# A change to a kernel

A Trainium2 kernel in raw Bass. Each change is traced through the code before it is run; then its result is given, and at the end why.

## The inputs

From the reference program:

~~~python
D_MODEL = 1024
BATCH = 1
SEQ = 2048
DEPTH = 1
D_MIX = D_MODEL
D_POOL = D_MIX // 2
D_SGU = D_MIX - D_POOL
POOL_WINDOWS = (2, 4, 8, 16)
N_POOL_GROUPS = len(POOL_WINDOWS)
POOL_GROUP = D_POOL // N_POOL_GROUPS
N_SGU_HEADS = 4
SGU_HEAD = D_SGU // N_SGU_HEADS
CHUNK = 128
SPLITS = (D_POOL, 2 * D_POOL, 2 * D_POOL + D_SGU, 2 * D_POOL + 2 * D_SGU)
D_IN_PROJ = 2 * D_POOL + 3 * D_SGU
DEEPNORM_ALPHA = (2.0 * DEPTH) ** 0.25
DEEPNORM_BETA = (8.0 * DEPTH) ** -0.25
LN_EPS = 1e-5
kernel_name = "hybrid_pool_sgu_deepnorm_adaln"
_drawn_inputs = setup_inputs
def setup_inputs(seed: int = 0) -> dict:
    key = jax.random.key(seed)
    ks = jax.random.split(key, 16)
    f32 = jnp.float32
    x = jax.random.normal(ks[0], (BATCH, SEQ, D_MODEL), f32)
    c = jax.random.normal(ks[1], (BATCH, D_MODEL), f32)
    w_ada = jax.random.normal(ks[2], (DEPTH, D_MODEL, 3 * D_MODEL), f32) * (0.5 * D_MODEL ** -0.5)
    b_ada = jax.random.normal(ks[3], (DEPTH, 3 * D_MODEL), f32) * 0.02
    w_in = jax.random.normal(ks[4], (DEPTH, D_MODEL, D_IN_PROJ), f32) * D_MODEL ** -0.5
    w_pool = jax.random.normal(ks[5], (DEPTH, N_POOL_GROUPS, POOL_GROUP, POOL_GROUP), f32) * POOL_GROUP ** -0.5
    pool_scale = 1.0 + 0.1 * jax.random.normal(ks[6], (DEPTH, D_POOL), f32)
    sgu_ln_g = 1.0 + 0.1 * jax.random.normal(ks[7], (DEPTH, N_SGU_HEADS, SGU_HEAD), f32)
    sgu_ln_b = 0.02 * jax.random.normal(ks[8], (DEPTH, N_SGU_HEADS, SGU_HEAD), f32)
    w_sgu = jax.random.normal(ks[9], (DEPTH, N_SGU_HEADS, CHUNK, CHUNK), f32) * CHUNK ** -0.5
    b_sgu = 1.0 + 0.1 * jax.random.normal(ks[10], (DEPTH, N_SGU_HEADS, CHUNK), f32)
    w_out = jax.random.normal(ks[11], (DEPTH, D_MIX, D_MODEL), f32) * (D_MIX ** -0.5 * DEEPNORM_BETA)
    ln_g = 1.0 + 0.1 * jax.random.normal(ks[12], (DEPTH, D_MODEL), f32)
    ln_b = 0.02 * jax.random.normal(ks[13], (DEPTH, D_MODEL), f32)
    return {"x": x, "c": c, "w_ada": w_ada, "b_ada": b_ada, "w_in": w_in,
            "w_pool": w_pool, "pool_scale": pool_scale, "sgu_ln_g": sgu_ln_g,
            "sgu_ln_b": sgu_ln_b, "w_sgu": w_sgu, "b_sgu": b_sgu, "w_out": w_out,
            "ln_g": ln_g, "ln_b": ln_b}
def setup_inputs(seed=0):
    import zlib
    import numpy as np
    out = dict(_drawn_inputs(seed))
    spreads = {}
    factors = {'b_ada': 8.0,
     'pool_scale': 8.0,
     'sgu_ln_g': 8.0,
     'sgu_ln_b': 64.0,
     'b_sgu': 8.0,
     'ln_b': 2.772}
    for name, (base, spread) in spreads.items():
        noise = np.random.default_rng([zlib.crc32(name.encode()), seed]).standard_normal(out[name].shape)
        drawn = base * np.exp(spread * noise) if base else spread * noise
        out[name] = __import__('jax').numpy.asarray(drawn.astype(out[name].dtype))
    for name, factor in factors.items():
        out[name] = (out[name] * factor).astype(out[name].dtype)
    return out
~~~

## The kernel

This version passes the check below. Parts that the changes do not touch are left out, as marked.

~~~python
from contextlib import ExitStack
import concourse.bass as bass
from concourse import mybir
ALU = mybir.AluOpType
ACT = mybir.ActivationFunctionType
F32 = mybir.dt.float32
F32R = mybir.dt.float32r
P = 128
T = 512
TILES = T // P
G = 4
WINDOWS = (2, 4, 8, 16)
# ... lines 13 to 21 left out
MOD_COLS = 16
POOL_AFTER = (7, 10, 14, 18)
SGU_AFTER = (8, 10, 14, 17)
MIX_IN = (9, 11, 15, 19)
YS_IN = (10, 12, 16, 20)
FIRST_POOL_AFTER = (8, 11, 14, 18)
FIRST_SGU_AFTER = (10, 11, 14, 17)
FIRST_MIX_IN = (11, 12, 15, 19)
FIRST_YS_IN = (11, 12, 16, 20)
EARLY = (0, 4, 5, 6, 1, 2, 3, 7)
EARLY_CHANNEL = (4, 5, 6)
EARLY_LANDING = {0: 2, 4: 0, 5: 1, 6: 3, 1: 2, 2: 0, 3: 1, 7: 3}
FIRST_LOOP = 8
LAST_SPLITS_IN = {18: (20,), 19: (21, 22), 20: (23, 24, 25, 26, 27)}
LAST_ORDER = ((0, 0, (0, 1, 2)), (1, 0, (0, 1, 2)), (0, 0, (3,)), (1, 0, (3,)), (0, 1, (0, 1, 2, 3)),
              (1, 1, (0, 1, 2, 3)), (2, 0, (0, 1, 2, 3)), (2, 1, (0, 1, 2, 3)), (3, 0, (0, 1, 2, 3)))
LAST_DONE = ((0, 0), (1, 0), (0, 1), (1, 1), (2, 0), (2, 1), (3, 0), (3, 1), (3, 2))
# ... lines 39 to 52 stand in the diff
        self.sem, self.per_chunk, self.n = sem, per_chunk, per_chunk
    def begin(self, chunk):
        assert self.n == self.per_chunk
        self.chunk, self.n = chunk, 0
    def then(self, eng, instruction):
        self.n += 1
        instruction.then_inc(self.sem, 1)
        eng.wait_ge(self.sem, self.chunk * self.per_chunk + self.n)
def hybrid_layer(nc, x, x_channels, w_units, mod_units, vectors, b_gate, ln_g, ln_b, b_sgu, w_pool, w_sgu, out):
    D = x.shape[1]
    KT = D // P
    HALF = D // 2
    CHUNKS = x.shape[0] // T
    ALPHA = 2.0 ** 0.25
    assert D == 1024 and KT == 8 and CHUNKS >= 3 and UNITS % S_SLOTS == 0
    x_tiles = x.rearrange("(c j p) d -> c j p d", j=TILES, p=P)
    out_tiles = out.rearrange("(c j p) d -> c j p d", j=TILES, p=P)
    token_rows = nc.dram_tensor("token_rows", [2, T], F32).ap()
    with ExitStack() as ctx:
        def sb(name, shape, dt=F32):
            return ctx.enter_context(nc.sbuf_tensor(name, shape, dt))
        def sem(name):
            return ctx.enter_context(nc.semaphore(name))
        hH, hL = sb("h_high", [P, KT, T], F32R), sb("h_low", [P, KT, T], F32R)
        yH, yL = sb("y_high", [P, KT, T], F32R), sb("y_low", [P, KT, T], F32R)
        wF = sb("w_float", [P, F_SLOTS, 1024])
        wH, wL = sb("w_high", [P, S_SLOTS, 1024], F32R), sb("w_low", [P, S_SLOTS, 1024], F32R)
# ... lines 80 to 82 left out
        gv = sb("v_gelu", [P, TILES, T])
        wS, mS = sb("w_spare", [P, 1024]), sb("mod_spare", [P, 2, 1024])
        meanB, rstdB = sb("x_mean_rows", [P, T])[:, :], sb("x_rstd_rows", [P, T])[:, :]
# ... lines 86 to 89 left out
        X = sb("xa", [P, HALO + T])
        S = [sb("sum_a", [P, HALO + T]), sb("sum_b", [P, HALO + T])]
        hF = [s[:, HALO:] for s in S]
        halo = sb("xa_halo", [P, G, HALO])
        pH, pL = sb("pooled_high", [P, T], F32R), sb("pooled_low", [P, T], F32R)
        tanh = sb("tanh", [P, T])
        sga, sgb = sb("gate_a", [P, T]), sb("gate_b", [P, T])
        ug = sb("u_gelu", [P, T])
        mixed = sb("mixed", [P, T])
        yP = sb("y_pool", [P, T])
# ... lines 100 to 102 left out
        csilu = sb("c_silu", [P, KT])
# ... lines 104 to 115 left out
        macc = gv
# ... lines 117 to 119 left out
        xT = xn.rearrange("p j d -> p (j d)").rearrange("p (k t) -> p k t", t=T)
        wpF, bsguB, wsN = sgb, mixed, yP
        bgate_row = wS[0:1, :]
        A = ctx.enter_context(nc.psum_tensor("bank_a", [P, 4, T], F32))
        B = ctx.enter_context(nc.psum_tensor("bank_b", [P, 4, T], F32))
# ... lines 125 to 131 left out
        wsgu_landed, bgate_landed = sem("wsgu_landed"), sem("b_gate_landed")
        const_ready, ident_zero, mask_ready = sem("const_ready"), sem("ident_zero"), sem("mask_ready")
        x_rstd, v_rstd, z_rstd = sem("x_rstd_ready"), sem("v_rstd_ready"), sem("z_rstd_ready")
        w_high, w_low = sem("w_high_ready"), sem("w_low_ready")
# ... lines 136 to 138 left out
        mod_multiplied, mod_used = sem("mod_unit_used_by_tensor"), sem("mod_unit_used_by_vector")
        gate_added = sem("gate_unit_added")
        mod_summed, mod_ready = sem("mod_summed"), sem("mod_ready")
# ... lines 142 to 150 left out
        x_stats, x_ready, x_turned = sem("x_stats_ready"), sem("x_norm_ready"), sem("x_turned")
        h_high, h_low, h_full = sem("h_high_ready"), sem("h_low_ready"), sem("h_float_ready")
        x_last = sem("x_norm_ready_by_vector")
        v_gelu, v_stats, v_norm = sem("v_gelu_ready"), sem("v_stats_ready"), sem("v_norm_ready")
# ... lines 155 to 169 left out
        def wait(eng, s, value):
            if not isinstance(value, int) or value > 0:
                eng.wait_ge(s, value)
# ... lines 173 to 177 left out
        def places(first):
            if first:
# ... lines 180 to 189 left out
        def mod_column(k):
            return k + 1 if k < SINGLE else 3 + k // 2
        def w_of(c, n):
            if isinstance(c, int) and c == 0 and n in EARLY:
# ... lines 194 to 197 left out
        def m_slot(m):
            n = m_sem(m)
            return z[:, n, :] if n < TILES else (lngB[:, :], lnbB[:, :], mS[:, 0, :], mS[:, 1, :])[n - TILES]
# ... lines 201 to 205 left out
        def _(sp):
            def load_w(c, n):
                wait(sp, w_low, c * UNITS + n - F_SLOTS + 1)
                sp.dma_start(wF[:, n % F_SLOTS, :], w_units[n % UNITS]).then_inc(w_landed[n % F_SLOTS], 16)
            def load_m(m):
                before = m - M_SLOTS
                if before in PE_MODS:
                    sp.wait_ge(mod_multiplied, PE_MODS.index(before) + 1)
                elif before >= 0:
                    sp.wait_ge(mod_used, DVE_MODS.index(before) + 1)
                sp.dma_start(m_slot(m), mod_units[m]).then_inc(m_landed[m_sem(m)], 16)
            sp.dma_start(vec_rows[:, :], vectors).then_inc(vec_landed, 16)
            def load_early(unit):
                i = EARLY_LANDING[unit]
                held = [u for u in EARLY[:EARLY.index(unit)] if EARLY_LANDING[u] == i]
                if held:
# ... lines 222 to 229 stand in the diff
            load_m(3)
            load_early(4)
            load_m(4)
            load_m(5)
            load_early(5)
            load_early(6)
            load_m(6)
            load_m(7)
            load_early(1)
            for m in range(8, 12):
                load_m(m)
            load_early(2)
            sp.dma_start(wsN[:, :].rearrange("p (h s) -> p h s", h=G),
                         w_sgu.rearrange("h t s -> t h s")).then_inc(wsgu_landed, 16)
            sp.dma_start(wpF[:, :].rearrange("p (g d) -> p g d", g=G),
                         w_pool.rearrange("g c d -> c g d")).then_inc(small_landed, 16)
            sp.dma_start(bsguB[:, :], b_sgu.broadcast_to([P, G * P])).then_inc(small_landed, 16)
            for m in range(12, MOD_COLS):
# ... lines 248 to 255 stand in the diff
                        load_w(c, n + 2 * AHEAD)
                    if last and 6 <= n < 6 + 4:
                        sp.wait_ge(h_high, CHUNKS * KT)
                        sp.dma_start(xn[:, n - 6, :], w_units[IN_UNITS + 4 + n - 6]).then_inc(last_landed[n - 6], 16)
                    if first and n == 14:
# ... lines 261 to 272 stand in the diff
                        sp.dma_start(out_tiles[c - 1, j], z[:, j, :]).then_inc(z_stored[j], 16)
                    if not last and 6 <= n < 6 + TILES:
                        j = n - 6
                        sp.wait_ge(h_high, (c + 1) * KT)
                        sp.dma_start(xn[:, j, :], x_tiles[c + 1, j]).then_inc(xn_landed[j], 16)
                    if not last and n == 16:
                        sp.wait_ge(x_rstd, (c + 2) * TILES)
                        sp.dma_start(token_rows[0].rearrange("(j p) -> p j", p=P), xmv[:, :, 0],
                                     allow_slow_non_contiguous=True)\
                            .then_inc(rows_stored, 16)
                        sp.dma_start(token_rows[1].rearrange("(j p) -> p j", p=P), xrs[:, :],
                                     allow_slow_non_contiguous=True)\
                            .then_inc(rows_stored, 16)
                        for i in range(TILES):
                            sp.dma_start(xT[:, 2 * i:2 * i + 2, :], x_channels[c + 1][:, 2 * i:2 * i + 2, :])\
                                .then_inc(xT_landed[i], 16)
                    if not last and n == 17:
                        sp.wait_ge(rows_stored, (c + 1) * 32)
                        for r, rows in enumerate((meanB, rstdB)):
                            sp.dma_start(rows, token_rows[r:r + 1, :].broadcast_to([P, T]))\
                                .then_inc(token_rows_landed, 16)
                    if 17 <= n < 17 + TILES:
                        j = n - 17
                        if first:
                            sp.wait_ge(gate_added, GATE_UNITS + 1)
                            sp.wait_ge(gate_summed, 2)
                        else:
                            sp.wait_ge(z_stored[j], c * 16)
                        sp.dma_start(z[:, j, :], x_tiles[c, j]).then_inc(z_landed[j], 16)
            run_chunks(sp, chunk)
            for j in range(TILES - 1):
                sp.wait_ge(z_ready, (CHUNKS - 1) * TILES + j + 1)
                sp.dma_start(out_tiles[CHUNKS - 1, j], z[:, j, :]).then_inc(z_stored[j], 16)
            for half in range(2):
                cut = slice(half * HALF, (half + 1) * HALF)
                sp.wait_ge(tail_halves, half + 1)
                sp.dma_start(out_tiles[CHUNKS - 1, TILES - 1][:, cut], z[:, TILES - 1, cut])\
                    .then_inc(z_stored[TILES - 1], 16)
            for j in range(TILES):
                sp.wait_ge(z_stored[j], (CHUNKS + (j == TILES - 1)) * 16)
        @block.gpsimd
        def _(pool):
# ... lines 315 to 342 left out
            def chunk(c, first, last):
                if not first:
# ... lines 345 to 356 left out
        def _(act):
            def early_high(unit):
                i = EARLY_LANDING[unit]
                nth = sum(1 for u in EARLY[:EARLY.index(unit) + 1] if EARLY_LANDING[u] == i)
                act.wait_ge(early_landed[i], nth * 16)
                nc.scalar.activation(early_w(unit)[0], early_float(unit), ACT.Copy).then_inc(w_high, 1)
            def split_high(c, n):
                wait(act, unit_done, c * UNITS + n - S_SLOTS + 1)
                before = sum(1 for u in EARLY if EARLY_LANDING[u] == n % F_SLOTS) - len(EARLY) // F_SLOTS
                act.wait_ge(w_landed[n % F_SLOTS], (c * (UNITS // F_SLOTS) + n // F_SLOTS + 1 + before) * 16)
                nc.scalar.activation(wH[:, n % S_SLOTS, :], wF[:, n % F_SLOTS, :], ACT.Copy).then_inc(w_high, 1)
            def h_evacuate(c, k):
                shift, scale = modc[:, k // 2, k % 2:k % 2 + 1], modc[:, k // 2, 2 + k % 2:3 + k % 2]
                if isinstance(c, int) and c == 0:
                    act.wait_ge(x_turned, k + 1)
                    act.wait_ge(mod_ready, mod_column(k))
                    wait(act, h_low, k - 1)
                    bank = B[:, early_bank(k), :]
                    nc.scalar.activation(hH[:, k, :], bank, ACT.Identity, bias=shift, scale=scale).then_inc(h_high, 1)
                    nc.scalar.activation(hF[k % 2], bank, ACT.Identity, bias=shift, scale=scale).then_inc(h_full, 1)
                else:
# ... lines 378 to 381 left out
                    nc.scalar.activation(hH[:, k, :], xT[:, k, :], ACT.Identity, bias=shift, scale=scale)\
                        .then_inc(h_high, 1)
            act.wait_ge(vec_turned, 1)
            nc.scalar.activation(cols[:, :], B[:, 3, 0:V_ROWS], ACT.Copy).then_inc(vec_ready, 1)
            act.wait_ge(vec_ready, 1)
            nc.scalar.activation(ctanh[:, :], cols[:, V_C:V_C + KT], ACT.Tanh, scale=0.5).then_inc(c_tanh, 1)
            for j in range(TILES - 1):
                act.wait_ge(x_offset, j + 1)
                nc.scalar.activation(xn[:, j, :], xn[:, j, :], ACT.Identity, bias=xoff[:, j:j + 1],
                                     scale=xrs[:, j:j + 1]).then_inc(x_ready, 1)
# ... lines 392 to 412 left out
            nc.scalar.activation(wt[:, :], B[:, 3, :], ACT.Copy).then_inc(wt_ready, 1)
# ... lines 414 to 417 left out
            nc.scalar.activation(X[:, HALO:], B[:, 0, :], ACT.Copy).then_inc(xa_copied, 1)
            split_high(0, FIRST_LOOP)
            act.wait_ge(unit_done, V_UNITS + 2)
            nc.scalar.activation(tanh[:, :], B[:, 1, :], ACT.Tanh, scale=0.5).then_inc(ga_tanh, 1)
            act.wait_ge(unit_done, V_UNITS + 3)
            nc.scalar.activation(ug[:, :], B[:, 2, :], ACT.Gelu).then_inc(u_gelu, 1)
# ... lines 424 to 426 left out
            def chunk(c, first, last):
                pool_after, sgu_after, mix_in, ys_in = places(first)
                for n in range(FIRST_LOOP if first else 0, IN_UNITS + 1 if last else UNITS):
# ... lines 430 to 436 left out
                    if n > V_UNITS and g < G:
                        act.wait_ge(unit_done, c * UNITS + n)
                        if step == 0:
                            wait(act, pooled, c * G + g)
                            nc.scalar.activation(X[:, HALO:], B[:, 0, :], ACT.Copy).then_inc(xa_copied, 1)
                        if step == 1:
                            wait(act, gb_gated, c * G + g)
                            nc.scalar.activation(tanh[:, :], B[:, 1, :], ACT.Tanh, scale=0.5).then_inc(ga_tanh, 1)
                            act.wait_ge(pooled, c * G + g + 1)
                            nc.scalar.activation(pH[:, :], S[(g + 1) % 2][:, HALO:], ACT.Copy).then_inc(p_high, 1)
                        if step == 2:
                            wait(act, ys_mixed, c * G + g)
                            nc.scalar.activation(ug[:, :], B[:, 2, :], ACT.Gelu).then_inc(u_gelu, 1)
                        if step == 3:
                            act.wait_ge(ga_gated, c * G + g + 1)
                            nc.scalar.activation(tanh[:, :], B[:, 3, :], ACT.Tanh, scale=0.5).then_inc(gb_tanh, 1)
# ... lines 453 to 467 left out
                    if first and n == IN_UNITS - 1:
                        act.wait_ge(gate_summed, 2)
                        for half, bank in enumerate((A[:, 0, :], B[:, 0, :])):
# ... lines 471 to 477 left out
        def _(dve):
            vec = nc.vector
            def early_low(unit):
                dve.wait_ge(w_high, EARLY.index(unit) + 1)
                high, low = early_w(unit)
                vec.tensor_tensor(low, early_float(unit), high.bitcast(F32), ALU.subtract).then_inc(w_low, 1)
            def split_low(c, n):
                dve.wait_ge(w_high, c * UNITS + n + 1)
                vec.tensor_tensor(wL[:, n % S_SLOTS, :], wF[:, n % F_SLOTS, :],
                                  wH[:, n % S_SLOTS, :].bitcast(F32), ALU.subtract).then_inc(w_low, 1)
            def h_split(c, k):
                dve.wait_ge(h_high, c * KT + k + 1)
                if isinstance(c, int) and c == 0:
                    dve.wait_ge(h_full, k + 1)
                vec.tensor_tensor(hL[:, k, :], hF[k % 2], hH[:, k, :].bitcast(F32), ALU.subtract).then_inc(h_low, 1)
# ... lines 493 to 498 left out
            def x_stats_of(c, j):
                dve.wait_ge(xn_landed[j], (c + 1) * 16)
                for h in range(2):
                    last = vec.bn_stats(xst[:, j, h, :], xn[:, j, h * HALF:(h + 1) * HALF])
                aggregate(x_steps, [xmv[:, j, :]], [xst[:, j, :, :].rearrange("p a b -> p (a b)")], last)
                vec.tensor_scalar(xve[:, j:j + 1], xmv[:, j, 1:2], EPS, None, ALU.add).then_inc(x_stats, 1)
            def x_normalise(c, k):
                dve.wait_ge(token_rows_landed, c * 32)
                dve.wait_ge(xT_landed[k // 2], c * 16)
                vec.tensor_tensor(xT[:, k, :], xT[:, k, :], meanB, ALU.subtract).then_inc(x_centred, 1)
                dve.wait_ge(x_centred, (c - 1) * KT + k + 1)
                vec.tensor_tensor(xT[:, k, :], xT[:, k, :], rstdB, ALU.mult).then_inc(xT_ready, 1)
            def mod_sum(m):
                m_wait(dve, m)
                if m < 2 * SINGLE:
# ... lines 514 to 520 stand in the diff
                        ins = vec.tensor_scalar(acc, rows, c_col, None, ALU.mult)
                    else:
                        ins = vec.scalar_tensor_tensor(out=acc, in0=rows, scalar=c_col, in1=acc,
                                                       op0=ALU.mult, op1=ALU.add)
                    if a < 1024 // wide - 1:
                        setup.then(dve, ins)
                ins.then_inc(mod_used, 1)
                dve.wait_ge(mod_used, DVE_MODS.index(m) + 1)
            setup.begin(0)
            x_steps.begin(0)
            dve.wait_ge(vec_ready, 1)
            dve.wait_ge(c_tanh, 1)
            setup.then(dve, vec.scalar_tensor_tensor(out=csilu[:, :], in0=ctanh[:, :], scalar=1.0,
                                                     in1=cols[:, V_C:V_C + KT], op0=ALU.add, op1=ALU.mult))
            vec.tensor_scalar(csilu[:, :], csilu[:, :], 0.5, None, ALU.mult).then_inc(c_ready, 1)
# ... lines 536 to 541 left out
            def mod_cols_of(i):
                if i == 0:
                    dve.wait_ge(mod_multiplied, 2)
                else:
                    dve.wait_ge(mod_summed, i)
                q, ks = (i // 2, slice(i % 2, i % 2 + 1)) if i < SINGLE else (i - 2, slice(0, 2))
                bias = cols[:, V_SHIFT:V_SHIFT + 2 * KT].rearrange("p (s k) -> p s k", s=2)[:, :, 2 * q:2 * q + 2]
                sums = B[:, 3, :].rearrange("p (s k r) -> p s k r", s=2, k=2)[:, :, :, 0]
                vec.tensor_tensor(modc[:, q, :].rearrange("p (s k) -> p s k", s=2)[:, :, ks], sums[:, :, ks],
                                  bias[:, :, ks], ALU.add).then_inc(mod_ready, 1)
            dve.wait_ge(x_rstd, TILES)
            vec.tensor_scalar(xn[:, TILES - 1, :], xn[:, TILES - 1, :], xmv[:, TILES - 1, 0:1],
                              xrs[:, TILES - 1:TILES], ALU.subtract, ALU.mult).then_inc(x_last, 1)
            mod_cols_of(0)
            early_low(0)
            mod_sum(3)
            h_split(0, 0)
            mod_cols_of(1)
            early_low(4)
            h_split(0, 1)
# ... lines 562 to 591 stand in the diff
                if k == 0:
                    ins = vec.tensor_scalar(gateB[:, :], rows, csilu[:, k:k + 1], None, ALU.mult)
                else:
                    dve.wait_ge(gate_added, k)
                    ins = vec.scalar_tensor_tensor(out=gateB[:, :], in0=rows, scalar=csilu[:, k:k + 1],
                                                   in1=gateB[:, :], op0=ALU.mult, op1=ALU.add)
                ins.then_inc(gate_added, 1)
            def gate_bias():
                dve.wait_ge(bgate_landed, 16)
                dve.wait_ge(gate_added, GATE_UNITS)
                vec.tensor_tensor(gateB[0:1, :], gateB[0:1, :], bgate_row, ALU.add).then_inc(gate_added, 1)
            def small_weights():
                dve.wait_ge(small_high, 2)
# ... lines 605 to 613 stand in the diff
                for h in range(G):
                    cut = slice(h * P, (h + 1) * P)
                    last = vec.scalar_tensor_tensor(out=E[:, h, :], in0=B[:, 3, cut], scalar=halfc[:, 2 * G + h:2 * G + h + 1],
                                                    in1=bsguB[:, cut], op0=ALU.mult, op1=ALU.add)
                last.then_inc(e_ready, 1)
            def pooling(c, g, first):
                w = WINDOWS[g]
                if g == 0 and first:
                    dve.wait_ge(const_ready, 4 + HALO)
                wait(dve, p_low, c * G + g)
                wait(dve, h_low, (c + 1) * KT)
                dve.wait_ge(xa_copied, c * G + g + 1)
                pool_steps.then(dve, vec.tensor_copy(X[:, 0:HALO], halo[:, g, :]))
                src = X
                for level in range(g + 1):
# ... lines 629 to 631 left out
                    pool_steps.then(dve, vec.tensor_tensor(dst[:, lo:], src[:, lo:],
                                                           src[:, lo - shift:HALO + T - shift], ALU.add))
                    src = dst
                dst = S[(g + 1) % 2]
                vec.tensor_copy(halo[:, g, :], X[:, T:])
                mean = vec.scalar_tensor_tensor(out=dst[:, HALO:], in0=src[:, HALO:], scalar=1.0 / w,
                                                in1=X[:, HALO:], op0=ALU.mult, op1=ALU.subtract)
                if first:
# ... lines 640 to 648 left out
            def gate(tanh_ready, gated, out_t, bank, value):
                dve.wait_ge(tanh_ready, value)
                vec.scalar_tensor_tensor(out=out_t[:, :], in0=tanh[:, :], scalar=1.0, in1=B[:, bank, :],
                                         op0=ALU.add, op1=ALU.mult).then_inc(gated, 1)
            def y_pool(c, g):
                dve.wait_ge(pool_done, c * G + g + 1)
                wait(dve, yp_low, c * G + g)
# ... lines 656 to 658 left out
            def sgu_sum(c, g, first):
                dve.wait_ge(sgu_done, c * G + g + 1)
                wait(dve, ys_low, c * G + g)
                if first and g == 0:
# ... lines 663 to 666 left out
                addend = E[:, g:g + 1, :].broadcast_to([P, TILES, P])
# ... lines 668 to 722 left out
            def chunk(c, first, last):
                for steps in (pool_steps, v_steps, z_steps[0]):
                    steps.begin(c)
                if not first:
# ... lines 727 to 729 left out
                pool_after, sgu_after, mix_in, ys_in = places(first)
                if first:
                    first_branches(c)
                for n in range(FIRST_LOOP if first else 0, IN_UNITS + 1 if last else UNITS):
                    if not (last and n in LAST_SPLITS_IN):
                        split_low(c, n + AHEAD)
                    if not first and n < TILES + 1:
                        if n < TILES:
                            if n == 0:
                                dve.wait_ge(unit_done, c * UNITS)
                            z_half(c - 1, n, 1, B, TILES + n)
# ... lines 741 to 747 left out
                    if n > V_UNITS and g < G:
                        if step == 0:
                            pooling(c, g, first)
                        if step == 1:
                            pooled_low(c, g)
                            wait(dve, yp_ready, c * G + g)
                            gate(ga_tanh, ga_gated, sga, 1, c * G + g + 1)
                        if step == 3:
                            if first and g == 0:
                                dve.wait_ge(small_low, 1)
                            wait(dve, ys_ready, c * G + g)
                            gate(gb_tanh, gb_gated, sgb, 3, c * G + g + 1)
                    for g in range(G):
                        if n == pool_after[g] + 1:
                            y_pool(c, g)
                        if n == sgu_after[g] + 1:
                            sgu_sum(c, g, first)
# ... lines 765 to 777 left out
                                split_low(c, unit)
                            else:
                                i = unit - IN_UNITS - 4
                                dve.wait_ge(last_high, i + 1)
                                vec.tensor_tensor(lastL[:, i, :], xn[:, i, :], lastH[:, i, :].bitcast(F32),
                                                  ALU.subtract).then_inc(last_low, 1)
                    if n == V_UNITS + 1:
                        v_norm_of(c, 1)
                        v_stats_of(c, 2)
                        v_stats_of(c, 3)
                        v_norm_of(c, 2)
                        v_norm_of(c, 3)
                    if not last and n in X_CENTRE_IN:
                        for k in X_CENTRE_IN[n]:
# ... lines 792 to 801 stand in the diff
                    if n >= IN_UNITS + 4:
                        j = n - IN_UNITS - 4
                        if j == 0:
                            if first:
                                dve.wait_ge(gate_ready, 2)
                                dve.wait_ge(rows_landed, 32)
                            dve.wait_ge(unit_done, c * UNITS + IN_UNITS + 4)
                        z_half(c, j, 0, A, j)
            run_chunks(dve, chunk)
            z_steps[1].begin(CHUNKS - 1)
            tail_steps.begin(0)
            for nth, (j, half) in enumerate(LAST_DONE[:-3]):
                dve.wait_ge(last_done, nth + 1)
                z_half(CHUNKS - 1, j, half, (A, B)[half], nth)
# ... lines 816 to 819 left out
            for nth in range(len(LAST_DONE) - 3, len(LAST_DONE)):
# ... lines 821 to 823 left out
                bank = (A[:, j, :], B[:, j, 0:QUARTER], A[:, 0, 0:QUARTER])[piece]
# ... lines 825 to 840 left out
        def _(pe):
            mm = nc.tensor.matmul
            def product(bank, wh, wl, mh, ml, start, stop, passes=(0, 1, 2)):
                for n in passes:
                    last = mm(bank, wl if n == 2 else wh, ml if n == 1 else mh, start=start and n == 0,
                              stop=stop and n == 2)
                return last
            def token_unit(w, q, tiles, banks, actH, actL, j_order=range(TILES), parts=(0, 1), passes=(0, 1, 2)):
                for j in j_order:
                    cut = slice(j * P, (j + 1) * P)
                    for a in parts:
                        k, row = tiles[a], slice(a * T, (a + 1) * T)
# ... lines 853 to 858 left out
                    last = product(bank, w[0][:, cut], w[1][:, cut], hH[:, k, :], hL[:, k, :],
                                   start=(k == 0), stop=(k == KT - 1))
                return last
            def turn(k, j):
                return nc.tensor.transpose(B[:, early_bank(k), j * P:(j + 1) * P], xn[:, j, k * P:(k + 1) * P], ident[:, :])
            def turn_x(k):
                if k == 2 or k > 4 and k % 2:
                    pe.wait_ge(h_full, k)
                else:
                    pe.wait_ge(mod_ready, mod_column(k))
                for j in range(TILES):
                    last = turn(k, j)
                last.then_inc(x_turned, 1)
            def mod_own(m):
# ... lines 873 to 880 stand in the diff
                        c_col = csilu[:, 4 * (m % 2) + a:4 * (m % 2) + a + 1]
                        last = mm(B[:, 3, at:at + P], m_slot(m)[:, col:col + P], c_col.broadcast_to([P, P]),
                                  start=(m % 2 == 0 and a == 0 and s == 0), stop=(m == 1 and a == 3),
                                  skip_group_check=True)
                last.then_inc(mod_multiplied, 1)
            def mod_column_of(k):
                wait(pe, mod_ready, k)
                pe.wait_ge(mod_used, DVE_MODS.index(2 * k + 1) + 1)
                for s in range(2):
                    at, col = (2 * s + k % 2) * P, (k % 2) * 2 * P + s * P
                    last = mm(B[:, 3, at:at + P], macc[:, k // 2, col:col + P], ones[:, :],
                              start=(2 * k not in PE_MODS and s == 0), stop=True, skip_group_check=True)
                last.then_inc(mod_summed, 1)
            def mod_columns(q):
                pe.wait_ge(h_full, 2 * q)
# ... lines 896 to 902 stand in the diff
                    mm(A[:, 0, 0:P], ident[:, :], ones[:, :], start=True, stop=True)
            def turn_w_sgu():
                pe.wait_ge(mask_ready, 1)
                pe.wait_ge(h_full, KT)
                for h in range(G):
                    last = nc.tensor.transpose(B[:, 3, h * P:(h + 1) * P], wsN[:, h * P:(h + 1) * P], ident[:, :])
                last.then_inc(wt_turned, 1)
            def sgu_bias():
                pe.wait_ge(wt_ready, 1)
                mm(B[:, 3, :], ones[:, :], wt[:, :], start=True, stop=True).then_inc(e_done, 1)
            def pool_product(c, g):
                pe.wait_ge(p_low, c * G + g + 1)
                pe.wait_ge(v_gelu, (c + 1) * TILES)
                wait(pe, yp_ready, c * G + g - 1)
                product(A[:, g % 2, :], wpH[:, g, :], wpL[:, g, :], pH[:, :], pL[:, :],
                        start=True, stop=True).then_inc(pool_done, 1)
            def sgu_product(c, h):
                pe.wait_ge(v_norm, (c + 1) * TILES)
                wait(pe, ys_summed, c * G + h - 1)
                cut = slice(h * P, (h + 1) * P)
                for j in range(TILES):
                    last = mm(A[:, 2 + h % 2, j * P:(j + 1) * P], gv[:, j, cut], wt[:, cut],
                              start=True, stop=True)
                last.then_inc(sgu_done, 1)
            def early_v(k, passes):
                q = k // 2
                return token_unit(early_w(q), q, (2 * q, 2 * q + 1), A, hH, hL, parts=(k % 2,), passes=passes)
            def early_channel(unit, ks):
                pe.wait_ge(w_low, EARLY.index(unit) + 1)
                pe.wait_ge(h_low, ks[-1] + 1)
                return channel_unit(early_w(unit), B[:, unit - V_UNITS, :], ks)
            def early_high_passes(k):
                pe.wait_ge(h_high, k + 1)
                pe.wait_ge(w_low, EARLY.index(k // 2) + 1)
                early_v(k, (0, 1))
            def early_low_pass(k):
                pe.wait_ge(h_low, k + 1)
                return early_v(k, (2,))
            xa, ga, u = EARLY_CHANNEL
            pe.wait_ge(vec_landed, 16)
            pe.wait_ge(const_ready, 4)
            nc.tensor.transpose(B[:, 3, 0:V_ROWS], vec_rows[:, :], ident[0:V_ROWS, 0:V_ROWS]).then_inc(vec_turned, 1)
            warm(WARM_UP[0])
            pe.wait_ge(x_ready, 1)
# ... lines 947 to 991 stand in the diff
            early_low_pass(4)
            early_channel(xa, (4,))
            early_channel(ga, (4,))
            early_channel(u, (4,))
            early_high_passes(5)
            early_low_pass(5).then_inc(unit_done, 1)
            mod_columns(3)
            early_channel(xa, (5,))
            turn_x(6)
            early_channel(ga, (5,))
            early_channel(u, (5,))
            early_high_passes(6)
            turn_x(7)
            early_low_pass(6)
            early_channel(xa, (6,))
            early_channel(ga, (6,))
            early_channel(u, (6,))
            early_high_passes(7)
            turn_w_sgu()
            early_low_pass(7).then_inc(unit_done, 1)
            early_channel(xa, (7,)).then_inc(unit_done, 1)
            sgu_bias()
            early_channel(ga, (7,)).then_inc(unit_done, 1)
            early_channel(u, (7,)).then_inc(unit_done, 1)
            banks_of_group = ((0, xa_copied), (1, ga_gated), (2, u_gelu), (3, gb_gated))
            def last_block(j, half, i, bank, lo=0, hi=T):
# ... lines 1018 to 1020 left out
                for a, k in enumerate((i, G + i)):
                    row = slice(a * T + lo, a * T + hi)
# ... lines 1023 to 1025 left out
            def last_products(c):
                pe.wait_ge(yp_ready, (c + 1) * G)
                pe.wait_ge(ys_summed, (c + 1) * G)
                for j, half, parts in LAST_ORDER:
# ... lines 1030 to 1032 left out
                    for i in parts:
                        if half == 0 and j == 0:
                            pe.wait_ge(yp_low, c * G + i + 1)
                            pe.wait_ge(ys_low, c * G + i + 1)
                            pe.wait_ge(w_low, c * UNITS + IN_UNITS + i + 1)
                        if half == 1 and j == 0:
                            pe.wait_ge(last_low, i + 1)
                        done = last_block(j, half, i, (A, B)[half][:, j, :])
# ... lines 1041 to 1043 left out
                for lo, bank in ((0, B[:, TILES - 1, 0:QUARTER]), (QUARTER, A[:, 0, 0:QUARTER])):
# ... lines 1045 to 1047 left out
            def chunk(c, first, last):
                pool_after, sgu_after, _, _ = places(first)
                for n in range(V_UNITS + len(EARLY_CHANNEL) if first else 0, IN_UNITS if last else UNITS):
                    w = w_of(c, n)
                    pe.wait_ge(w_low, c * UNITS + n + 1)
                    if n < V_UNITS:
                        if n == 0:
                            wait(pe, z_added, c * 2 * TILES - TILES)
                        pe.wait_ge(h_low, c * KT + 2 * n + 2)
                        token_unit(w, n, (2 * n, 2 * n + 1), A, hH, hL).then_inc(unit_done, 1)
                    elif n < IN_UNITS:
# ... lines 1059 to 1061 left out
                        elif first:
# ... lines 1063 to 1065 left out
                        channel_unit(w, B[:, bank, :]).then_inc(unit_done, 1)
                        if n in pool_after:
                            if first and n == pool_after[0]:
# ... lines 1069 to 1072 left out
                        if first and n == IN_UNITS - 2:
                            pe.wait_ge(gate_added, GATE_UNITS + 1)
                            pe.wait_ge(yp_ready, G - 1)
                            pe.wait_ge(xa_copied, G)
                            for half, bank in enumerate((A[:, 0, :], B[:, 0, :])):
                                cut = slice(half * HALF, (half + 1) * HALF)
                                mm(bank, ones[:, :], gateB[:, cut], start=True, stop=True).then_inc(gate_summed, 1)
                    else:
                        half, q = (n - IN_UNITS) // 4, (n - IN_UNITS) % 4
                        if first and n == IN_UNITS:
# ... lines 1083 to 1092 left out
                        token_unit(w, q, (q, G + q), A if half == 0 else B, yH, yL).then_inc(unit_done, 1)
# ... lines 1094 to 1097 left out
def kernel(x, c, w_ada, b_ada, w_in, w_pool, pool_scale, sgu_ln_g, sgu_ln_b, w_sgu, b_sgu, w_out, ln_g, ln_b):
# ... lines 1099 to 1109 left out
    units = [by_rows(wi[2 * q:2 * q + 2, :, col_v:col_v + T]) for q in range(V_UNITS)]
    for g in range(G):
        units += [by_rows(wi[:, :, col + g * P:col + (g + 1) * P]) for col in (col_xa, col_ga, col_u, col_gb)]
# ... lines 1113 to 1116 left out
    for k in range(SINGLE):
        one = wa[:, :, 0:2, k * P:(k + 1) * P].reshape(kt, P, 2 * P)
        mods += [by_rows(one[4 * r:4 * r + 4]) for r in range(2)]
    for q in range(SINGLE // 2, 4):
        pair = wa[:, :, 0:2, 2 * q * P:2 * (q + 1) * P].reshape(kt, P, T)
# ... lines 1122 to 1126 left out
    arrays = {
        "x": x[0],
        "x_channels": x[0].T.reshape(kt, P, -1, T).transpose(2, 1, 0, 3),
# ... lines 1130 to 1132 left out
        "b_gate": b_ada[:, 2 * d:],
# ... lines 1134 to 1147 left out
~~~

## The check

Each version is built for the chip and then run in the instruction-level simulator with its race detector on. The run must end, and the outputs must be finite and agree with the reference within bounds. A version can fail by a data race, a semaphore race, a deadlock, NaN or inf, wrong values, a read of memory that it has not written, or a refusal by the build. The simulator fills memory that was never written with NaN and refuses most reads of bytes that still belong to an earlier tile.

## Change 1, to the kernel above

~~~diff
--- before.py
+++ after.py
@@ -39,14 +39,12 @@
 QUARTER = 256
 X_STATS_IN = {10: 0, 11: 1, 14: 2, 15: 3}
 X_CENTRE_IN = {19: (0, 1), 20: (2, 3), 21: (4, 5), 22: (6, 7)}
-GATE_LOADS_IN = {4: (20, 21), 5: (22, 23)}
-GATE_SUMS_IN = {8: 4, 9: 5, 12: 6, 13: 7}
 M_SLOTS = 8
 GATE_UNITS = 8
 SINGLE = 4
-PE_MODS = (0, 1, 2, 4)
+PE_MODS = (0, 1, 2, 4, 8)
 DVE_MODS = tuple(m for m in range(MOD_COLS) if m not in PE_MODS)
-WARM_UP = (18, 14)
+WARM_UP = (18, 6)
 V_C, V_SHIFT, V_SCALE, V_PS, V_LG, V_LB, V_ROWS = 0, 8, 16, 24, 28, 32, 36
 class Steps:
     def __init__(self, sem, per_chunk):
@@ -222,8 +220,9 @@
                     sp.wait_ge(w_low, EARLY.index(held[-1]) + 1)
                 sp.dma_start(early_float(unit), w_units[unit]).then_inc(early_landed[i], 16)
             for j in range(TILES):
+                if j == TILES - 1:
+                    load_m(0)
                 sp.dma_start(xn[:, j, :], x_tiles[0, j]).then_inc(xn_landed[j], 16)
-            load_m(0)
             load_m(1)
             load_early(0)
             load_m(2)
@@ -248,8 +247,10 @@
                 load_m(m)
             load_early(3)
             load_early(7)
-            for m in range(MOD_COLS, MOD_COLS + 4):
+            for m in range(MOD_COLS, MOD_COLS + GATE_UNITS):
                 load_m(m)
+            sp.wait_ge(w_low, len(EARLY))
+            sp.dma_start(bgate_row, b_gate).then_inc(bgate_landed, 16)
             def chunk(c, first, last):
                 for n in range(V_UNITS if first else 0, UNITS):
                     if n + 2 * AHEAD < IN_UNITS + 4 or not last:
@@ -261,12 +262,6 @@
                         sp.wait_ge(gate_added, 6)
                         sp.dma_start(lngB[:, :], ln_g.broadcast_to([P, D])).then_inc(rows_landed, 16)
                         sp.dma_start(lnbB[:, :], ln_b.broadcast_to([P, D])).then_inc(rows_landed, 16)
-                    if first and n in GATE_LOADS_IN:
-                        for m in GATE_LOADS_IN[n]:
-                            load_m(m)
-                    if first and n == 6:
-                        sp.wait_ge(w_low, len(EARLY))
-                        sp.dma_start(bgate_row, b_gate).then_inc(bgate_landed, 16)
                     if not first and 2 <= n < 2 + TILES:
                         j = n - 2
                         sp.wait_ge(z_ready, (c - 1) * TILES + j + 1)
@@ -514,7 +509,8 @@
                     k, fresh = m // 2, m % 2 == 0 or m - 1 in PE_MODS
                     acc, wide, first_col = macc[:, k // 2, (k % 2) * 2 * P:(k % 2 + 1) * 2 * P], 2 * P, 4 * (m % 2)
                 else:
-                    fresh, acc, wide, first_col = m % 4 == 0, macc[:, m // 4, :], T, 2 * (m % 4)
+                    fresh, acc = m % 4 == 0 or m - 1 in PE_MODS, macc[:, m // 4, :]
+                    wide, first_col = T, 2 * (m % 4)
                 for a in range(1024 // wide):
                     rows, c_col = m_slot(m)[:, a * wide:(a + 1) * wide], csilu[:, first_col + a:first_col + a + 1]
                     if fresh and a == 0:
@@ -562,30 +558,26 @@
             mod_sum(5)
             early_low(5)
             mod_cols_of(2)
+            early_low(6)
             mod_sum(6)
             h_split(0, 2)
-            early_low(6)
+            early_low(1)
             mod_sum(7)
-            early_low(1)
+            mod_sum(9)
             mod_cols_of(3)
-            mod_sum(8)
-            mod_sum(9)
+            mod_sum(10)
             h_split(0, 3)
-            mod_sum(10)
             mod_sum(11)
-            mod_cols_of(4)
             early_low(2)
             mod_sum(12)
+            mod_cols_of(4)
             mod_sum(13)
             h_split(0, 4)
+            mod_sum(14)
             h_split(0, 5)
-            mod_sum(14)
             mod_sum(15)
-            mod_cols_of(5)
             early_low(3)
-            h_split(0, 6)
             early_low(7)
-            h_split(0, 7)
             def gate_sum(k):
                 m_wait(dve, MOD_COLS + k)
                 rows = m_slot(MOD_COLS + k)
@@ -605,9 +597,17 @@
                 vec.tensor_tensor(wpL[:, :, :].rearrange("p g d -> p (g d)"), wpF[:, :],
                                   wpH[:, :, :].rearrange("p g d -> p (g d)").bitcast(F32), ALU.subtract)\
                     .then_inc(small_low, 1)
+            gate_sum(0)
+            mod_cols_of(5)
+            gate_sum(1)
             small_weights()
-            for k in range(GATE_UNITS // 2):
+            h_split(0, 6)
+            for k in range(2, 5):
                 gate_sum(k)
+            h_split(0, 7)
+            for k in range(5, GATE_UNITS):
+                gate_sum(k)
+            gate_bias()
             def sgu_bias():
                 dve.wait_ge(e_done, 1)
                 dve.wait_ge(small_high, 1)
@@ -792,10 +792,6 @@
                             x_normalise(c + 1, k)
                     if not last and n in X_STATS_IN:
                         x_stats_of(c + 1, X_STATS_IN[n])
-                    if first and n in GATE_SUMS_IN:
-                        gate_sum(GATE_SUMS_IN[n])
-                        if GATE_SUMS_IN[n] == GATE_UNITS - 1:
-                            gate_bias()
                     if not last and IN_UNITS <= n < IN_UNITS + 4:
                         for k in range(2 * (n - IN_UNITS), 2 * (n - IN_UNITS) + 2):
                             h_split(c + 1, k)
@@ -873,8 +869,21 @@
                 k = m // 2
                 pe.wait_ge(vec_ready, 1)
                 pe.wait_ge(c_ready, 1)
-                wait(pe, mod_ready, k)
+                if m < 2 * SINGLE:
+                    wait(pe, mod_ready, k)
+                else:
+                    pe.wait_ge(h_full, m // 2)
                 m_wait(pe, m)
+                if m >= 2 * SINGLE:
+                    for a in range(2):
+                        for i in range(4):
+                            col = a * T + i * P
+                            c_col = csilu[:, 2 * (m % 4) + a:2 * (m % 4) + a + 1]
+                            last = mm(B[:, 3, i * P:(i + 1) * P], m_slot(m)[:, col:col + P],
+                                      c_col.broadcast_to([P, P]), start=(m % 4 == 0 and a == 0 and i == 0), stop=False,
+                                      skip_group_check=True)
+                    last.then_inc(mod_multiplied, 1)
+                    return
                 for a in range(4):
                     for s in range(2):
                         at, col = (2 * s + k % 2) * P, (2 * a + s) * P
@@ -896,7 +905,7 @@
                 pe.wait_ge(mod_used, DVE_MODS.index(4 * q + 3) + 1)
                 for i in range(4):
                     last = mm(B[:, 3, i * P:(i + 1) * P], macc[:, q, i * P:(i + 1) * P], ones[:, :],
-                              start=(i == 0), stop=True, skip_group_check=True)
+                              start=(4 * q not in PE_MODS and i == 0), stop=True, skip_group_check=True)
                 last.then_inc(mod_summed, 1)
             def warm(n):
                 for _ in range(n):
@@ -947,45 +956,44 @@
             turn(0, 0)
             turn(1, 0)
             warm(WARM_UP[1])
+            pe.wait_ge(x_ready, 2)
+            turn(0, 1)
+            turn(1, 1)
             mod_own(0)
-            for j in (1, 2):
-                pe.wait_ge(x_ready, j + 1)
-                turn(0, j)
-                turn(1, j)
+            pe.wait_ge(x_ready, 3)
+            turn(0, 2)
+            turn(1, 2)
             mod_own(1)
             pe.wait_ge(x_last, 1)
             turn(0, TILES - 1).then_inc(x_turned, 1)
             turn(1, TILES - 1).then_inc(x_turned, 1)
-            pe.wait_ge(h_high, 1)
-            pe.wait_ge(w_high, 1)
-            early_v(0, (0,))
             mod_own(2)
+            early_high_passes(0)
             mod_column_of(1)
-            pe.wait_ge(w_low, 1)
-            early_v(0, (1,))
             early_low_pass(0)
             early_high_passes(1)
             turn_x(2)
             early_low_pass(1).then_inc(unit_done, 1)
-            early_channel(xa, (0, 1))
             mod_own(4)
             mod_column_of(2)
+            early_channel(xa, (0, 1))
             early_channel(ga, (0, 1))
             pe.wait_ge(h_full, 3)
             early_channel(u, (0, 1))
+            early_channel(xa, (2,))
+            early_channel(ga, (2,))
             early_high_passes(2)
-            early_channel(xa, (2,))
             mod_column_of(3)
-            early_channel(ga, (2,))
+            early_low_pass(2)
             turn_x(3)
-            early_low_pass(2)
             early_channel(u, (2,))
             early_high_passes(3)
+            mod_own(8)
             early_low_pass(3).then_inc(unit_done, 1)
+            early_channel(xa, (3,))
             mod_columns(2)
-            early_channel(xa, (3,))
+            early_channel(ga, (3,))
             turn_x(4)
-            early_channel(ga, (3,))
             early_channel(u, (3,))
             early_high_passes(4)
             turn_x(5)
~~~

### Trace

1. Hunks in order.
 - Constants: gate load/sum tables go; `PE_MODS` gains 8; `WARM_UP` becomes (18, 6).
 - SP: `load_m(0)` goes before the last `xn` tile; `load_m(16..23)` and `bgate_row` go ahead of the loop, and their loop copies go.
 - `mod_sum`: `fresh` also when m-1 is in `PE_MODS` for m >= 8.
 - DVE: `mod_sum(8)` goes; the set-up, gate sums and `gate_bias` are reordered and leave the loop.
 - PE: `mod_own` gains a form for m >= 8 (bank B3); the `start` of `mod_columns` is conditional; set-up reordered.

2. Index lists. `DVE_MODS` becomes 3,5,6,7,9,10,11,12,13,14,15. DVE calls `mod_sum` in that order, so `mod_used` ends at 11. PE calls `mod_own` as 0,1,2,4,8, matching `PE_MODS.index`; `mod_multiplied` ends at 5. `mod_columns(2)` waits for index(11)+1 = 7 and `mod_columns(3)` for 11. `mod_column_of(1..3)` wait for 1, 2, 4. All are reachable and in order.

3. Does the new `mod_own(8)` compute what `mod_sum(8)` did? The old form used rows `a*T` with column `2*(m%4)+a`. The new one takes `m_slot(8)[:, a*T+i*P : +P]` against `csilu[:, a]`, into B3 columns `i*P`. Contracting over partitions gives the sum that `ones` took from `macc`. For m=9, `fresh` is true, so `macc[:, 2, :]` is overwritten rather than read unwritten; 10 and 11 add. The value is complete.

4. Accumulation bits in B3. The first matmul (a=0, i=0) has `start` and clears the bank's bits. By the Trainium skill's PSUM page, a later matmul without it overwrites where the bit is clear and adds where set: i=1..3 at a=0 overwrite, a=1 adds. `mod_columns(2)` has `start=(4 * q not in PE_MODS and i == 0)`, False for q=2, so it adds. For q=3, 12 is not in `PE_MODS`, so it starts afresh. Between the two B3 groups PE issues `early_low_pass(3)` (bank A) and `early_channel(xa, (3,))` (B0), so no other start clears B3.

5. Is B3 free when `mod_own(8)` writes? It waits for `h_full` >= 4, whose fourth increment is the second read in `h_evacuate(0, 3)`. That waited for `mod_ready` >= 4, hence `mod_cols_of(3)` has read B3; and if `early_bank(3)` is B3, its two reads by ACT are also over. The next reader, `mod_cols_of(4)`, waits for `mod_summed` 4, and `turn_x(4)` waits for `mod_ready` 5. No race there. The operand shapes (128 columns, broadcast moving column) are those of the other branch.

6. Slots for `load_m`. m=16 replaces 8: waits for `mod_multiplied` 5. m=17..23 replace 9..15: `mod_used` 5..11. These come from `mod_own(8)` and `mod_sum(9..15)`, none of which needs a later SP load. m=12 waits for `mod_multiplied` 4, and 13..15 for `mod_used` 2..4. The unit loads of the loop are now behind `mod_used` 11 and `w_low` 8, but no set-up instruction printed needs loop loads. `lngB` is refilled after `gate_added` 6, when gate units 4 and 5, in slots 4 and 5, are consumed.

7. `bgate_row` is `wS[0:1, :]`; its DMA keeps `wait_ge(w_low, len(EARLY))`. `gate_bias` waits for `bgate_landed` and `gate_added` 8, giving 9, which PE waits for as `GATE_UNITS + 1`. Each `gate_sum(k)` for k > 0 waits for `gate_added` k. The chain stays ordered.

8. PE against DVE at the start. `mod_own(2)` waits for `mod_ready` 1, met by `mod_cols_of(0)` after `mod_multiplied` 2. `early_high_passes(0)` then needs `w_low` 1 and `h_high` 1; DVE issues `early_low(0)` next. `mod_column_of(1)` needs `mod_sum(3)`, which follows. `mod_cols_of(1)` then meets `mod_summed` 1. `early_low_pass(1)` needs `h_split(0, 1)`, reached after `early_low(4)`. No cycle.

9. Middle. `mod_column_of(2)` needs `mod_sum(5)`; `mod_cols_of(2)` follows `early_low(5)`, and PE's `ga` unit needing `w_low` 3 comes later than `mod_column_of(2)`. `u` needs `w_low` 4 (`early_low(6)`). `xa (2)` needs `h_low` 3, and `early_high_passes(2)` needs `w_low` 5. DVE gives all these before it stops at `mod_cols_of(3)`, which needs `mod_column_of(3)` and thus `mod_sum(7)`, already issued. Then `turn_x(3)`, `h_evacuate(0, 3)`, `mod_own(8)`. `early_low_pass(3)` needs `h_split(0, 3)`, which follows `mod_sum(10)`. `mod_columns(2)` needs `mod_sum(11)`, before `mod_cols_of(4)`.

10. Could a moved DVE wait meet ACT the wrong way round? `early_low(2)` now precedes `mod_cols_of(4)`, and `early_low(3)`, `early_low(7)` precede `mod_cols_of(5)`. If ACT issues `h_evacuate(0, 4)` ahead of `early_high(2)`, or `h_evacuate(0, 6)` ahead of `early_high(3)` or `early_high(7)`, there is a cycle through `mod_ready`. The order on ACT lies in the left-out lines 392 to 412, so this is neither shown nor excluded. `early_low(6)` ahead of `h_split(0, 2)` and `early_low(1)` right behind it are safe: an `h_evacuate(0, 2)` before them needs only `mod_ready` 3 and `h_low` 1, both earlier, and the old code already had `early_low(1)` before `mod_cols_of(3)`.

11. `small_weights` now precedes `h_split(0, 6)`; it waits for `small_high` 2 from ACT. If ACT first does `h_evacuate(0, 7)`, that needs `x_turned` 8, `mod_ready` 6, `h_low` 6. `turn_x(7)` stands before `early_low_pass(6)`, so `h_low` 7 is not needed. If the increments came after the `wt` copy, which needs `turn_w_sgu` behind `early_low_pass(6)`, it would close a cycle; that place is left out too.

12. End of the set-up. `mod_columns(3)` needs `h_full` 6 and `mod_used` 11; `mod_sum(15)` comes before `mod_cols_of(5)`. `gate_sum(0)` ahead of it needs m=16, freed by `mod_own(8)`. `h_split(0, 6)` follows `h_evacuate(0, 6)` with `mod_ready` 6 given; gate sums 2..4 need only loaded units. `h_split(0, 7)` needs `turn_x(7)`, which waits for `h_full` 7, not for `h_low` 7. Closed.

13. PE early reorder: `turn(0, 1)` and `turn(1, 1)` wait for `x_ready` 2, tile 2 for 3, the last for `x_last`; all four tiles precede the `x_turned` increments. `warm(6)` still writes only A0, before `early_v`. The `xa` and `ga` units keep `h_low` 2, and `u` its `h_full` 3. `Steps.then` for `setup` has one fewer use; its count is checked only in `begin`, called once before.

14. Weighing. The riskiest new access is `mod_own(8)` into shared B3; it is closed by `pe.wait_ge(h_full, m // 2)` and by the conditional `start`. The remaining risk is a deadlock decided by the unprinted ACT order of steps 10 and 11. Printed lines show no fault, so a pass is forecast with that reservation.

Verdict before the run: it passes the check (chance of passing: 72 in 100).

### Result

The version passed the check. It also gave the right result on a Trainium2 chip.

## Why change 1 passed

A near version read memory that it had not written, or went out of bounds:

~~~text
RuntimeError: Attempt to read data for sbuf tensor v_gelu (id: 18) accessed memory that's uninitialized
~~~

From that version to this one:

~~~diff
--- before.py
+++ after.py
@@ -510,5 +510,6 @@
                     acc, wide, first_col = macc[:, k // 2, (k % 2) * 2 * P:(k % 2 + 1) * 2 * P], 2 * P, 4 * (m % 2)
                 else:
-                    fresh, acc, wide, first_col = m % 4 == 0, macc[:, m // 4, :], T, 2 * (m % 4)
+                    fresh, acc = m % 4 == 0 or m - 1 in PE_MODS, macc[:, m // 4, :]
+                    wide, first_col = T, 2 * (m % 4)
                 for a in range(1024 // wide):
                     rows, c_col = m_slot(m)[:, a * wide:(a + 1) * wide], csilu[:, first_col + a:first_col + a + 1]
~~~

Moving unit 8 to the tensor engine removes `mod_sum(8)`, the only `mod_sum` that overwrote `macc[:, 2, :]` instead of adding to it. `mod_sum(9)` is now the first to touch those bytes. `macc = gv`, and `gv` is the buffer named `v_gelu`.

The near version has `fresh = m % 4 == 0`. For m=9 that is false, so its first instruction is `scalar_tensor_tensor` with `in1=acc`, which reads the unwritten accumulator. The message names `v_gelu` and uninitialised memory. It names no instruction, but these are the only lines that differ.

Here `fresh, acc = m % 4 == 0 or m - 1 in PE_MODS, macc[:, m // 4, :]` is true for m=9. The a=0 step is a plain `tensor_scalar` multiply, and a=1 and units 10 and 11 add to it. Units 0 to 7 already had this clause in the passing kernel.

Unit 8's share stays in bank B3. By the Trainium skill's PSUM page, a matmul without the start flag adds where the written bit is set. `start=(4 * q not in PE_MODS and i == 0)` is False for q=2, so `mod_columns(2)` adds units 9 to 11. The deciding rule is in the code: an accumulator's first access must overwrite.

The trace in hindsight. Step 3 decided it: "`fresh` is true, so `macc[:, 2, :]` is overwritten rather than read unwritten". Step 4 closed the PSUM half.

Three steps overstate. Step 6 says "no set-up instruction printed needs loop loads"; the scalar engine's printed set-up has `split_high(0, FIRST_LOOP)`, which waits for unit 8, and only the loop's `load_w` loads that unit. The run ended, so no cycle follows from it. Step 10 says `h_evacuate(0, 2)` "needs only `mod_ready` 3 and `h_low` 1"; it also has `act.wait_ge(x_turned, k + 1)`, value 3. Step 12 says gate sums 2..4 "need only loaded units"; they also have `dve.wait_ge(gate_added, k)`. Both extra waits are met earlier, so the conclusions stand.

Steps 10 and 11 left the scalar engine's order open because its lines are left out. The completed run settles that neither cycle arises in this version.

To carry over. When the first term of an accumulation moves to another engine, check that the next term overwrites the old accumulator, and that the final matmul adds to the moved term instead of restarting its bank.
